# A change to a kernel

A Trainium2 kernel in raw Bass. Each change is traced through the code before it is run; then its result is given, and at the end why.

## The inputs

From the reference program:

~~~python
D_MODEL = 1024
BATCH = 1
SEQ = 256
DEPTH = 1
N_MEM = 256
A_HEADS = 8
A_HEAD_DIM = 64
A_WIDTH = A_HEADS * A_HEAD_DIM
IDX_HEADS = 8
IDX_DIM = 64
TOPK_MAX = 256
Q_BLOCK = 128
CONV_WIDTH = 512
CONV_K = 3
X_HEADS = 4
X_HEAD_DIM = D_MODEL // X_HEADS
D_FF = 2816
ROPE_THETA = 10000.0
EPS = 1e-6
SPLITS = (A_WIDTH, A_HEAD_DIM, A_HEAD_DIM, IDX_HEADS * IDX_DIM, IDX_DIM, IDX_HEADS,
          CONV_WIDTH, CONV_WIDTH, CONV_WIDTH, D_MODEL, D_MODEL)
IN_WIDTH = (A_WIDTH + 2 * A_HEAD_DIM + IDX_HEADS * IDX_DIM + IDX_DIM + IDX_HEADS
            + 3 * CONV_WIDTH + 2 * D_MODEL)
DEPTH_2 = 2
N_A_LAYERS = DEPTH_2 // 2
N_B_LAYERS = DEPTH_2 - N_A_LAYERS
HEAD_DIM = 64
RWKV_HEADS = D_MODEL // HEAD_DIM
D_DECAY_LORA = max(32, int(round(1.8 * D_MODEL ** 0.5 / 32)) * 32)
D_AAA_LORA = max(32, int(round(1.8 * D_MODEL ** 0.5 / 32)) * 32)
D_MV_LORA = max(32, int(round(1.3 * D_MODEL ** 0.5 / 32)) * 32)
GN_EPS = 64e-5
N_Q_HEADS = D_MODEL // HEAD_DIM
def setup_inputs(seed=0):
    out = dict(first_inputs(seed))
    for name, value in second_inputs(seed + 1).items():
        if name != "x":
            out[name + "_2"] = value
    return out
def setup_inputs(seed=0):
    import zlib
    import numpy as np
    out = dict(_drawn_inputs(seed))
    spreads = {}
    factors = {'ffn2_post_g': 3.524,
     'ln_mix_2': 4.888,
     'ln_mlp_2': 3.497,
     'a_w1_2': 8.0,
     'a_w2_2': 8.0,
     'a_a1_2': 4.767,
     'a_a2_2': 4.774,
     'a_gn_g_2': 30.122,
     'a_gn_b_2': 31.937,
     'kv_norm_2': 8.0,
     'k_gain_2': 8.0,
     'b_q_gain_2': 8.0,
     'b_sinks_2': 200.0}
    for name, (base, spread) in spreads.items():
        noise = np.random.default_rng([zlib.crc32(name.encode()), seed]).standard_normal(out[name].shape)
        drawn = base * np.exp(spread * noise) if base else spread * noise
        out[name] = __import__('jax').numpy.asarray(drawn.astype(out[name].dtype))
    for name, factor in factors.items():
        out[name] = (out[name] * factor).astype(out[name].dtype)
    return out
~~~

## The kernel

This version passes the check below. Parts that the changes do not touch are left out, as marked.

~~~python
from contextlib import ExitStack
import numpy as np
import concourse.bass as bass
from concourse import mybir
F32 = mybir.dt.float32
F32R = mybir.dt.float32r
U8 = mybir.dt.uint8
ALU = mybir.AluOpType
ACT = mybir.ActivationFunctionType
AX = mybir.AxisListType.X
P = 128
SEQ = 256
NT = SEQ // P
# ... lines 14 to 18 left out
DFF = 2816
# ... lines 20 to 36 left out
GAINS = {}
_at = 0
for _n, _rows in (("ffn1_pre", 8), ("mix_pre", 8), ("mem", 8), ("xattn_pre", 8), ("ffn2_pre", 8), ("ln_mix", 16),
# ... lines 40 to 46 left out
for _n, _w in (("ident", 128), ("cos", 64), ("sin", 64), ("causal", 384), ("invalid", 384), ("dist", 384), ("tri", 128),
# ... lines 48 to 50 left out
N_CONST = _at
LEVELS = 5
HALF = P // 2
def shape_constants():
    c = np.zeros((P, N_CONST), np.float32)
# ... lines 56 to 60 left out
    put("ident", eye)
# ... lines 62 to 85 left out
class Lane:
    def __init__(self, eng, results):
        self.e, self.results, self.reached, self.last = eng, results, {}, None
    def one(self, sem=None):
        sem = self.results if sem is None else sem
# ... lines 91 to 97 left out
        self.sem, self.before = sem, before
def stage(sem, n):
    return (sem.sem, sem.before + n) if isinstance(sem, Later) else (sem, n)
class Plan:
    def __init__(self):
        self.src, self.raw, self.split, self.raw_before, self.split_before, self.load_count = [], [], [], [], [], []
# ... lines 104 to 106 left out
    def add(self, src, slot=None):
        c = len(self.src)
        slot = self.next if slot is None else slot % SPLIT_SLOTS
        self.next = (slot + 1) % SPLIT_SLOTS
        raw = split = slot
        self.src.append(src)
        self.raw.append(raw)
        self.split.append(split)
        self.raw_before.append(self.raw_last.get(raw))
        self.split_before.append(self.split_last.get(split))
        self.raw_last[raw], self.split_last[split] = c, c
# ... lines 118 to 120 left out
def build(nc, a, out):
    with ExitStack() as ctx:
# ... lines 123 to 126 left out
        def sem(name):
            return ctx.enter_context(nc.semaphore(name))
# ... lines 129 to 134 left out
        XA, XB, MID = (xa_hi, xa_lo), (xb_hi, xb_lo), (mid_hi, mid_lo)
        h = sb("h", [P, NT, D])
        consts = sb("consts", [P, N_CONST])
# ... lines 138 to 146 left out
        def const(name):
            at, w = CONSTS[name]
            return consts[:, at:at + w]
        ident = const("ident")
# ... lines 151 to 157 left out
        consts_loaded, gains_ready, half_ready = sem("consts_loaded"), sem("gains_ready"), sem("half_ready")
        out_stored, levels_loaded = sem("out_stored"), sem("levels_loaded")
        plan = Plan()
        def load_chunk(sp, c):
            if plan.raw_before[c] is not None:
                sp.wait_ge(lo_done, plan.raw_before[c] + 1)
            s = plan.raw[c]
            for dst, src in plan.src[c](raw[:, s]):
                sp.dma_start(dst, src).then_inc(raw_loaded[s], 16)
        def two_rows(w, k, c0, n, wide=None):
            def src(slot):
                return [(slot[:, j, 0:n], w[(k + j) * P:(k + j + 1) * P, c0:c0 + n]) for j in range(2)]
            return src
        split_next = {"hi": 0, "lo": 0}
        def split_hi(A, upto):
            while split_next["hi"] < min(upto, len(plan.src)):
                c = split_next["hi"]
                split_hi_one(A, c, raw_loaded[plan.raw[c]], 32 * plan.load_count[c],
                             None if plan.split_before[c] is None else plan.split_before[c] + 1, plan.raw[c], plan.split[c])
                split_next["hi"] += 1
        def split_hi_one(A, c, loaded, loaded_n, used_n, r, s):
            A.e.wait_ge(loaded, loaded_n)
            if used_n is not None:
                A.e.wait_ge(chunk_used, used_n)
            A.e.activation(w_hi[:, s], raw[:, r], ACT.Copy).then_inc(hi_done, 1)
        def split_lo(V, upto):
            while split_next["lo"] < min(upto, len(plan.src)):
                c = split_next["lo"]
                split_lo_one(V, c, plan.raw[c], plan.split[c])
                split_next["lo"] += 1
# ... lines 188 to 190 left out
        def product(e, dst, x, k, t, s, j, c0, n, start, stop):
            xh, xl = x[0][:, k, t * P:(t + 1) * P], x[1][:, k, t * P:(t + 1) * P]
            wh, wl = w_hi[:, s, j, c0:c0 + n], w_lo[:, s, j, c0:c0 + n]
# ... lines 194 to 200 left out
        def ahead(layer, held):
            c = layer.end
            while c < len(plan.src) and (plan.split_before[c] is None or plan.split_before[c] < layer.end - held):
                c += 1
            return c
        class Product:
            def __init__(self, w, kts, blocks):
                self.blocks, self.kts, self.first = blocks, kts, []
                for c0, n in blocks:
                    self.first.append(len(plan.src))
                    for k in range(0, kts, 2):
                        plan.add(two_rows(w, k, c0, n))
                self.end = len(plan.src)
            def last(self, b):
                return self.first[b] + self.kts // 2
            def pe(self, T, b, x, dst, ready, free=None):
                if ready is not None:
                    T.e.wait_ge(*stage(*ready))
                if free is not None:
                    T.e.wait_ge(*stage(*free))
                n = self.blocks[b][1]
                for m in range(self.kts // 2):
                    c = self.first[b] + m
                    T.e.wait_ge(lo_done, c + 1)
                    for t in range(NT):
                        for j in range(2):
                            k = 2 * m + j
                            mm = product(T.e, dst(t)[:, 0:n], x, k, t, plan.split[c], j, 0, n, k == 0, k == self.kts - 1)
                    mm.then_inc(chunk_used, 1)
            def pe_token(self, T, b, t, x, dst, turn, ms):
                n = self.blocks[b][1]
                for m in ms:
                    c = self.first[b] + m
                    T.e.wait_ge(lo_done, c + 1)
                    T.e.wait_ge(*turn.column_at(t, 2 * m + 1))
                    for j in range(2):
                        k = 2 * m + j
                        mm = product(T.e, dst(t)[:, 0:n], x, k, t, plan.split[c], j, 0, n, k == 0, k == self.kts - 1)
# ... lines 239 to 246 left out
            def pe_by_token(self, T, b, x, dst, ready):
                T.e.wait_ge(*stage(*ready))
                n = self.blocks[b][1]
                for t in range(NT):
                    for m in range(self.kts // 2):
                        c = self.first[b] + m
                        T.e.wait_ge(lo_done, c + 1)
                        for j in range(2):
                            k = 2 * m + j
                            mm = product(T.e, dst(t)[:, 0:n], x, k, t, plan.split[c], j, 0, n, k == 0, k == self.kts - 1)
# ... lines 257 to 266 left out
        class Rms:
            squared, mean, ready = sem("norm_squared"), sem("norm_mean"), sem("norm_rstd")
# ... lines 269 to 272 left out
            def act(self, A, t, src, junk, ready):
                A.e.wait_ge(*ready)
# ... lines 275 to 278 left out
            def pool(self, G):
                G.e.wait_ge(half_ready, 1)
                for t in range(NT):
                    G.e.wait_ge(self.mean, NT * self.n + t + 1)
                    G.e.tensor_tensor(self.st[:, t:t + 1], self.st[:, t:t + 1], half[:, 0:1], ALU.pow).then_inc(*G.one(self.ready))
        class ToColumns:
# ... lines 285 to 296 left out
            def pe_token(self, T, t, src, ready):
                T.e.wait_ge(*ready)
                for g in range(2):
# ... lines 300 to 302 left out
                    for k in range(4):
                        mm = T.e.transpose(tp[:, g, k * P:(k + 1) * P], src(t)[:, (4 * g + k) * P:(4 * g + k + 1) * P], ident)
# ... lines 305 to 320 left out
            def pe(self, T, src, ready):
                T.e.wait_ge(*stage(*ready))
                for n in range(self.kts // 2):
                    if n >= 2:
                        T.e.wait_ge(*self.done_at(2 * (n - 1)))
                    for j in range(2):
                        for t in range(NT):
                            at = (2 * j + t) * P
                            mm = T.e.transpose(tp[:, n % 2, at:at + P], src(2 * n + j, t), ident)
                    mm.then_inc(*T.one(self.turned))
            def act(self, A, x, gain=None, free=None):
                if free is not None:
                    A.e.wait_ge(*free)
                for k in range(self.kts):
                    A.e.wait_ge(self.turned, self.turned0 + k // 2 + 1)
                    src = tp[:, (k // 2) % 2, (k % 2) * SEQ:(k % 2 + 1) * SEQ]
                    scale = 1.0 if gain is None else gains[:, gain + k:gain + k + 1]
                    A.e.activation(x[0][:, k, :], src, ACT.Copy, scale=scale).then_inc(*A.one(self.hi))
            def dve(self, V, x, gain=None):
                for k in range(self.kts):
                    V.e.wait_ge(self.hi, self.hi0 + 2 * (k // 2 + 1))
                    src = tp[:, (k // 2) % 2, (k % 2) * SEQ:(k % 2 + 1) * SEQ]
                    scale = 1.0 if gain is None else gains[:, gain + k:gain + k + 1]
                    V.e.scalar_tensor_tensor(x[1][:, k, :], src, scale, x[0][:, k, :].bitcast(F32), ALU.mult, ALU.subtract).then_inc(*V.one(self.done))
            def act_plain(self, A, x, gain):
                for k in range(self.kts):
                    A.e.wait_ge(self.turned, self.turned0 + k // 2 + 1)
                    src = tp[:, (k // 2) % 2, (k % 2) * SEQ:(k % 2 + 1) * SEQ]
                    scale = 1.0 if gain is None else gains[:, gain + k:gain + k + 1]
                    A.e.activation(x[:, k, :], src, ACT.Copy, scale=scale).then_inc(*A.one(self.done_plain))
        class PreNorm:
            scaled = sem("norm_scaled")
            def __init__(self, gain, scratch, x, deferred=False, second=None):
                self.rms, self.turn = Rms(), ToColumns(plain=x is None, by_token=deferred, sets=1 if second is None else 2)
                self.gain, self.scratch, self.x, self.deferred = gain, scratch, x, deferred
                self.targets = [(x, gain)] + ([] if second is None else [second])
            def act(self, A, src, ready, free=None, plain=None):
                for t in range(NT):
                    self.rms.act(A, t, src, self.junk(t), ready)
                if plain is None:
# ... lines 361 to 363 left out
            def dve(self, V, src, plain=False):
# ... lines 365 to 367 left out
                for t in range(NT):
                    V.e.wait_ge(self.rms.ready, NT * self.rms.n + t + 1)
                    V.e.tensor_scalar(rows(self.scratch)[:, t, :], src(t), self.rms.st[:, t:t + 1], None, ALU.mult).then_inc(*V.one(self.scaled))
                if not plain:
                    self.turn.dve(V, self.x, self.gain)
            def start(self, n):
# ... lines 374 to 383 stand in the diff
                split_hi(A, first + KT // 2)
                self.turn.act_token(A, 1, *self.targets)
                self.act_rms(A, ready)
# ... lines 387 to 396 stand in the diff
                split_lo(V, first + KT // 2)
                self.turn.dve_token(V, 1, *self.targets)
                for t in range(NT):
                    self.rms.dve(V, t)
            def rstd(self, t):
                return self.rms.st[:, t:t + 1]
            def rstd_ready(self):
                return self.rms.ready, NT * (self.rms.n + 1)
            def junk(self, t):
                return rows(self.scratch)[:, t, :]
            def pe(self, T):
                self.turn.pe(T, lambda k, t: rows(self.scratch)[:, t, k * P:(k + 1) * P], (self.scaled, NT * (self.n + 1)))
        class PostNorm:
# ... lines 410 to 416 left out
            def sp(self, sp, wait=None):
                if wait is not None:
                    sp.wait_ge(*wait)
                sp.dma_start(gain_b[self.b][:, :], self.g.partition_broadcast(P)).then_inc(self.gain_loaded, 16)
            def act(self, A, t, ready):
                self.rms.act(A, t, lambda t: acc[:, t, :], rows(self.scratch)[:, t, :], ready)
# ... lines 423 to 429 left out
            def dve_apply(self, V, t):
                V.e.wait_ge(self.rms.ready, NT * self.rms.n + t + 1)
# ... lines 432 to 439 left out
        class FeedForward:
# ... lines 441 to 443 left out
            def __init__(self, norm, up, gate, down, total, x, scratch):
                self.norm = norm
                self.gated = gate is not None
# ... lines 447 to 451 left out
                self.ups = KT // 2
                self.period = self.ups + self.tiles
                self.ring = 6 if self.gated else 4
                self.c0 = len(plan.src)
                self.base = plan.next
                for i in range(self.trips + 1):
                    if i < self.trips:
                        for m in range(self.ups):
                            plan.add(self.up_src(i, m), self.slot(m))
                    if i > 0:
                        for m in range(self.tiles):
                            plan.add(self.down_src(i - 1, m), self.slot(self.ups + m) if i < self.trips else self.base + self.ring + m)
# ... lines 464 to 484 left out
                    at = self.down[bass.ds(i * self.wide + m * P, P), :]
                    return [(slot[:, n, :], at[:, n * 512:(n + 1) * 512]) for n in range(2)]
                return src
            def start(self, i):
# ... lines 489 to 496 stand in the diff
                    for m in range(self.period):
                        s = self.slot(m)
                        c = base + m
                        sp.wait_ge(lo_done, c - self.ring + 1)
                        src = self.up_src(i, m) if m < self.ups else self.down_src(i - 1, m - self.ups)
                        for dst, at in src(raw[:, s]):
                            sp.dma_start(dst, at).then_inc(raw_loaded[s], 16)
                for c in range(self.end - self.tiles, self.end):
                    load_chunk(sp, c)
            def loads(self, i, m):
                one = self.start(1) + m
                return plan.load_count[one] + (i - 1) * (self.period // self.ring)
# ... lines 509 to 519 left out
            def act_middle(self, A, i):
                A.e.wait_ge(chunk_used, self.start(i) + self.ups)
                if isinstance(i, int) and i == 0:
                    A.e.wait_ge(self.norm.ready, NT * (self.norm.n + 1))
# ... lines 524 to 534 left out
            def dve_middle(self, V, i):
                if isinstance(i, int) and i == 0:
                    V.e.wait_ge(self.norm.ready, NT * (self.norm.n + 1))
# ... lines 538 to 551 left out
            def pe_up(self, T, i):
                if not (isinstance(i, int) and i == 0):
                    T.e.wait_ge(self.made, self.rows0 + NT * i)
                for m in range(self.ups):
# ... lines 556 to 561 left out
            def pe_up_token(self, T, i, t, ms, turn=None):
                for m in ms:
                    T.e.wait_ge(lo_done, self.start(i) + m + 1)
                    if turn is not None:
# ... lines 566 to 574 left out
            def pe_down_token(self, T, i, t):
                final = i == self.trips - 1
                for m in range(self.tiles):
                    c = self.end - self.tiles + m if final else self.start(i + 1) + self.ups + m
                    T.e.wait_ge(lo_done, c + 1)
                    for n in range(2):
                        mm = product(T.e, acc[:, t, n * 512:(n + 1) * 512], self.tail_mid(t) if final else MID, m, t, plan.split[c], n, 0, 512,
# ... lines 582 to 585 left out
            def pe_down(self, T, i, first):
                T.e.wait_ge(self.mid_cols, self.banks0 + self.banks * (i + 1))
                for m in range(self.tiles):
                    T.e.wait_ge(lo_done, self.start(i + 1) + self.ups + m + 1)
                    for t in range(NT):
                        for n in range(2):
                            mm = product(T.e, acc[:, t, n * 512:(n + 1) * 512], MID, m, t, self.slot(self.ups + m), n, 0, 512,
                                         first and m == 0, False)
                    mm.then_inc(chunk_used, 1)
            def pe_turn_token(self, T, t):
                T.e.wait_ge(self.made, self.rows0 + NT * (self.trips - 1) + t + 1)
                for k in range(self.tiles):
                    mm = T.e.transpose(tp[:, t, k * P:(k + 1) * P], self.mid_rows[:, t, k * P:(k + 1) * P], ident)
# ... lines 599 to 601 left out
            def pe_tail(self, T):
                i = self.trips - 1
                T.e.wait_ge(self.made, self.rows0 + NT * i)
                if self.gated:
                    self.pe_up_token(T, i, 0, range(self.ups)).then_inc(self.half_up, 1)
# ... lines 607 to 609 left out
                    self.pe_up_token(T, i, 1, range(self.ups))
# ... lines 611 to 625 left out
            def pe_turn(self, T, i):
# ... lines 627 to 629 left out
                for b in range(self.banks):
                    for j in range(2):
                        for t in range(NT):
                            at = (2 * b + j) * P
                            mm = T.e.transpose(tp[:, b, (2 * j + t) * P:(2 * j + t + 1) * P], self.mid_rows[:, t, at:at + P], ident)
                    mm.then_inc(self.mid_turned, 1)
            def pe(self, T, pre, h_ready, acc_free=None):
                pre.turn.pe_token(T, 0, h_rows, h_ready(0))
                self.pe_up_token(T, 0, 0, range(0, 3), pre.turn)
                pre.turn.pe_token(T, 1, h_rows, h_ready(1))
                self.pe_up_token(T, 0, 0, range(3, 4), pre.turn)
                self.pe_up_token(T, 0, 1, range(0, 4), pre.turn)
                self.pe_turn(T, 0)
                if acc_free is not None:
                    T.e.wait_ge(*acc_free)
                self.pe_up(T, 1)
                self.pe_down(T, 0, True)
                self.pe_turn(T, 1)
                with T.e.Fori(2, self.trips - 1) as i:
                    self.pe_up(T, i)
                    self.pe_down(T, i - 1, False)
                    self.pe_turn(T, i)
                self.pe_tail(T)
            def lane(self, L, upto, one, middle, out):
                upto(L, self.c0 + self.ups)
                middle(L, 0)
                upto(L, self.start(1) + self.ups)
                out(L, 0)
                upto(L, self.start(1) + self.period)
                middle(L, 1)
                with L.e.Fori(2, self.trips - 1) as i:
                    for m in range(self.ups):
                        one(L, i, m)
                    out(L, i - 1)
                    for m in range(self.ups, self.period):
                        one(L, i, m)
                    middle(L, i)
                for m in range(self.ups):
                    one(L, self.trips - 1, m)
                out(L, self.trips - 2)
                for m in range(self.ups, self.period):
# ... lines 671 to 682 left out
            def act(self, A, post=None):
                self.lane(A, split_hi, self.hi_one, self.act_middle, lambda L, i: self.turn_out(L, i, True))
# ... lines 685 to 687 left out
                if self.gated:
# ... lines 689 to 691 left out
                    split_hi(A, self.end)
                    A.e.wait_ge(chunk_used, self.start(i) + self.ups)
                    self.act_middle_token(A, i, 1)
                    split_hi(A, self.end + 1)
                    post.act(A, 0, acc_at(self, 0))
                    self.act_out_token(A, 1)
                    split_hi(A, self.end + 2)
                else:
                    A.e.wait_ge(chunk_used, self.start(i) + self.ups)
                    for t in range(NT):
                        self.act_middle_token(A, i, t)
                    split_hi(A, self.end - 2)
                    for t in range(NT):
                        self.act_out_token(A, t)
                    split_hi(A, self.end + 2)
            def dve(self, V, post=None):
                self.lane(V, split_lo, self.lo_one, self.dve_middle, lambda L, i: self.turn_out(L, i, False))
# ... lines 709 to 711 left out
                if self.gated:
                    self.dve_middle_token(V, i, 0)
                    self.dve_out_token(V, 0)
                    split_lo(V, self.end)
                    self.dve_middle_token(V, i, 1)
                    split_lo(V, self.end + 1)
                    post.dve_mean(V, 0)
                    self.dve_out_token(V, 1)
                    split_lo(V, self.end + 2)
                    post.dve_apply(V, 0)
                else:
                    for t in range(NT):
                        self.dve_middle_token(V, i, t)
                    split_lo(V, self.end - 2)
                    for t in range(NT):
                        self.dve_out_token(V, t)
                    split_lo(V, self.end + 2)
        x_loaded = sem("x_loaded")
        gains_loaded = sem("gains_loaded")
        gain_rows = [rows(7)[:, 0, 0:P], rows(7)[:, 0, P:2 * P]]
# ... lines 732 to 740 stand in the diff
                for name, v in vectors:
                    v = v.rearrange("a (k p) -> (a k) p", p=P)
                    at = GAINS[name]
                    sp.dma_start(gain_rows[0][at:at + v.shape[0], :], v).then_inc(gains_loaded, 16)
                at = GAINS["kv_norm"]
# ... lines 746 to 751 stand in the diff
                T.e.wait_ge(gains_loaded, 160)
                n = GAIN_SPLIT
                T.e.transpose(gp[:, 0, 0:n], gain_rows[0][0:n, :], ident[0:n, 0:n]).then_inc(*T.one(gains_turned))
                T.e.transpose(gp[:, 0, n:n + 48], gain_rows[1][0:48, :], ident[0:48, 0:48]).then_inc(*T.one(gains_turned))
# ... lines 756 to 758 left out
                A.e.activation(gains[:, 0:n], gp[:, 0, 0:n], ACT.Copy).then_inc(*A.one(gains_ready))
                A.e.activation(gains[:, GAINS["mu"]:GAINS["mu"] + 48], gp[:, 0, n:n + 48], ACT.Copy).then_inc(*A.one(gains_ready))
                A.e.wait_ge(*A.last)
            def dve(self, V):
                V.e.wait_ge(consts_loaded, 16)
# ... lines 764 to 769 stand in the diff
        setup = SetUp()
        def h_rows(t):
            return h[:, t, :]
        w = {n: a[n][0] for n in ("ffn1_w1", "ffn1_w3", "ffn1_w2", "w_in", "w_a_out", "w_b_out", "w_out", "xattn_w_q",
                                  "xattn_w_kv", "xattn_w_o", "ffn2_w1", "ffn2_w3", "ffn2_w2")}
        ffn1_pre = PreNorm(GAINS["ffn1_pre"], 6, XA, True)
        ffn1 = FeedForward(ffn1_pre.rms, w["ffn1_w1"], w["ffn1_w3"], w["ffn1_w2"], DFF, XA, 5)
        ffn1_post = PostNorm(a["ffn1_post_g"][0], 0.5, 6, 0)
        def flat(slot, at, n):
            return arena[slot][:, at:at + n]
        class Mix:
# ... lines 781 to 824 left out
            def sp(self, sp):
                for c in range(self.proj.first[0], self.yb.first[0]):
                    load_chunk(sp, c)
                self.post.sp(sp)
                for c in range(self.yb.first[0], self.out.end):
                    load_chunk(sp, c)
                xattn.sp_memory(sp)
# ... lines 832 to 840 left out
            def pe(self, T):
                self.proj.pe_first(T, 0, XA, self.bank(0), self.pre.turn, ffn1_post.h_at)
# ... lines 843 to 846 left out
                for n in range(5):
                    if n >= 2:
                        T.e.wait_ge(self.columns, n - 1)
                    for j in range(2):
                        slot, at = srcs[2 * n + j]
                        for t in range(NT):
                            mm = T.e.transpose(tp[:, n % 2, (2 * j + t) * P:(2 * j + t + 1) * P], rows(slot)[:, t, at:at + P], ident)
                    mm.then_inc(*T.one(self.turned))
                T.e.wait_ge(self.m_rows, NT)
                for n in range(2):
                    T.e.wait_ge(self.columns, 4 + n)
                    for j in range(2):
                        for t in range(NT):
                            at = (2 * n + j) * P
                            mm = T.e.transpose(tp[:, (n + 1) % 2, (2 * j + t) * P:(2 * j + t + 1) * P], self.m_row[:, t, at:at + P], ident)
# ... lines 862 to 875 left out
                for n in range(2):
                    T.e.wait_ge(self.m_cols, n + 1)
                    for j in range(2):
                        for t in range(NT):
                            at = (2 * n + j) * P
                            mm = T.e.transpose(tp[:, (n + 1) % 2, (2 * j + t) * P:(2 * j + t + 1) * P], self.gate_b[:, t, at:at + P], ident)
# ... lines 882 to 902 left out
                for t in range(NT):
                    T.e.wait_ge(self.normed, t + 1)
                    for c in range(t + 1):
                        for g in range(2):
                            if n >= 2:
                                T.e.wait_ge(self.p_columns, n - 1)
                            for j in range(4):
                                mm = T.e.transpose(tp[:, n % 2, j * P:(j + 1) * P], self.logits[t][:, 4 * g + j, c * P:(c + 1) * P], ident)
# ... lines 911 to 927 left out
            def act_take(self, A, b, dst, func=ACT.Copy):
                split_hi(A, self.proj.last(b) + 5)
# ... lines 930 to 932 left out
            def act(self, A):
                A.e.wait_ge(*self.pre.rstd_ready())
                self.act_take(A, 0, lambda t: rows(0)[:, t, 0:512])
                split_hi(A, self.proj.last(1) + 5)
# ... lines 937 to 940 left out
                split_hi(A, self.proj.last(2) + 5)
# ... lines 942 to 968 left out
                split_hi(A, self.proj.last(7) + 6)
                for t in range(NT):
# ... lines 971 to 974 left out
                    split_hi(A, self.proj.last(8) + 4 * t)
# ... lines 976 to 987 left out
                split_hi(A, self.ya.end + 4)
                self.merge.act(A, XA)
                split_hi(A, self.out.end + 4)
# ... lines 991 to 993 left out
            def dve(self, V):
                split_lo(V, self.proj.last(2) + 5)
                V.e.wait_ge(self.taken, 6)
                n_rope = 0
                for slot, c0, heads in ((0, 0, 9), (0, 640, 6), (1, 0, 3)):
                    for t in range(NT):
                        x = rows(slot)[:, t, c0:c0 + heads * HD].rearrange("p (h d) -> p h d", h=heads)
# ... lines 1001 to 1009 left out
                    split_lo(V, split_next["lo"] + 2)
# ... lines 1011 to 1014 left out
                split_lo(V, self.proj.last(4) + 5)
# ... lines 1016 to 1019 left out
                split_lo(V, self.proj.last(5) + 5)
# ... lines 1021 to 1043 left out
                for t in range(NT):
# ... lines 1045 to 1049 left out
                    for m in range(TOPK // 8):
                        if m % 2:
                            split_lo(V, min(split_next["lo"] + 1, self.proj.last(7) + 5))
# ... lines 1053 to 1069 left out
                split_lo(V, self.proj.last(7) + 5)
# ... lines 1071 to 1081 left out
                split_lo(V, self.proj.last(7) + 6)
                V.e.wait_ge(self.yb_hi, 1)
                V.e.tensor_tensor(XB[1][:, 4:8, :], self.yb_cols, XB[0][:, 4:8, :].bitcast(F32), ALU.subtract).then_inc(*V.one(self.yb_done))
                for t in range(NT):
                    split_lo(V, self.proj.last(8) + 4 * t)
# ... lines 1087 to 1091 left out
                split_lo(V, self.proj.last(9) + 5)
# ... lines 1093 to 1096 left out
                split_lo(V, self.ya.end + 4)
# ... lines 1098 to 1114 left out
                split_lo(V, self.out.end + 4)
# ... lines 1116 to 1120 left out
        class MemoryAttention:
# ... lines 1122 to 1142 left out
            def sp(self, sp):
                for c in range(self.kv.first[0], self.kv.end):
                    load_chunk(sp, c)
                self.post.sp(sp, ffn1_post.freed)
                for c in range(self.q.first[0], self.out.end):
                    load_chunk(sp, c)
# ... lines 1149 to 1159 left out
            def pe(self, T):
                for b in range(2):
                    self.q.pe(T, b, XA, lambda t: acc[:, t, b * 512:(b + 1) * 512], self.pre.turn.complete(), (self.kv_taken, 6 + 2 * b))
                self.q_turn.pe(T, lambda k, t: rows(6)[:, t, k * P:(k + 1) * P], (self.q_taken, 4))
                T.e.wait_ge(*self.q_turn.complete())
                n = 0
                for t in range(NT):
                    for g in range(2):
                        if n >= 2:
                            T.e.wait_ge(*stage(self.exped, 2 * (n - 1)))
                        for e in range(2):
                            head = 2 * g + e
                            for j in range(2):
                                mm = T.e.matmul(gp[:, g, e * SEQ:(e + 1) * SEQ], cols(4)[:, 2 * head + j, t * P:(t + 1) * P],
                                                cols(2)[:, 2 * head + j, :], start=j == 0, stop=j == 1)
                        mm.then_inc(*T.one(self.logit))
                        n += 1
                T.e.wait_ge(*stage(self.normed, NT))
                for head in range(X_HEADS):
                    if head >= 2:
                        T.e.wait_ge(*stage(self.p_columns, head - 1))
                    for c in range(2):
                        for t in range(NT):
                            mm = T.e.transpose(tp[:, head % 2, (2 * c + t) * P:(2 * c + t + 1) * P], self.probs[:, t, head, c * P:(c + 1) * P], ident)
                    mm.then_inc(*T.one(self.p_turned))
                for head in range(X_HEADS):
                    T.e.wait_ge(*stage(self.p_columns, head + 1))
                    if head >= 2:
                        T.e.wait_ge(*stage(self.o_done, head - 1))
                    for j in range(2):
                        for c in range(2):
                            mm = T.e.matmul(gp[:, head % 2, j * SEQ:(j + 1) * SEQ], rows(3)[:, c, head * XHD + j * P:head * XHD + (j + 1) * P],
                                            self.p_cols[:, c, head, :], start=c == 0, stop=c == 1)
                    mm.then_inc(*T.one(self.o))
                self.out.pe(T, 0, XB, lambda t: acc[:, t, 0:512], (self.o_done, X_HEADS))
                self.out.pe_by_token(T, 1, XB, lambda t: acc[:, t, 512:1024], (self.o_done, X_HEADS))
            def take_kv(self, A, b):
                split_hi(A, self.kv.last(b) + 4)
# ... lines 1198 to 1200 left out
            def act(self, A):
# ... lines 1202 to 1210 left out
                for b in range(2):
                    split_hi(A, self.q.last(b) + 4)
# ... lines 1213 to 1232 left out
                split_hi(A, ahead(self.out, 4))
            def dve(self, V):
                split_lo(V, self.kv.last(1))
                for t in range(NT):
                    self.pre.rms.dve(V, t)
                split_lo(V, self.kv.last(2) + 2)
                for t in range(NT):
                    self.pre.turn.dve_token(V, t, *self.pre.targets)
                split_lo(V, self.q.end + 4)
# ... lines 1242 to 1260 left out
                split_lo(V, ahead(self.out, 4))
# ... lines 1262 to 1273 left out
        class TimeMix:
            R, K, V, W, A, G = range(6)
            GROUPS = R_HEADS // 4
            def __init__(self):
# ... lines 1278 to 1316 left out
                early = plan.raw[self.out.first[0] + 4]
                spare = lambda first, n: raw[:, first:first + n].rearrange("p r j c -> p (r j c)")
                by_head = lambda x: x.rearrange("p (m s) -> p m s", m=4)
                late, mid = plan.raw[self.out.first[0]], plan.raw[self.out.first[0] + 2]
# ... lines 1321 to 1339 left out
            def sp(self, sp):
                ahead = self.out.first[0] + 4
                second = self.prods[2].first[1]
                for c in range(self.prods[0].first[0], self.prods[0].end):
                    load_chunk(sp, c)
                self.bias(sp, 1, 0, a["a_w0_2"][0], xattn.post.freed)
                self.bias(sp, 2, 1, a["a_a0_2"][0], ffn2_post.freed)
                for c in range(self.prods[0].end, second):
                    load_chunk(sp, c)
                self.bias(sp, 3, 0, a["a_k_k_2"][0], (self.w_in, NT))
                for c in range(second, self.prods[2].end):
                    load_chunk(sp, c)
                self.bias(sp, 4, 0, a["a_r_k_2"][0].rearrange("h d -> (h d)"), (self.kk_raw, NT))
                self.bias(sp, 5, 1, a["a_k_a_2"][0], (self.a_in, NT))
                for c in range(self.prods[2].end, ahead):
                    load_chunk(sp, c)
                sp.wait_ge(self.y_done, self.GROUPS)
                sp.dma_start(self.gn_gain, a["a_gn_g_2"][0].partition_broadcast(P)).then_inc(self.g2_loaded, 16)
                sp.dma_start(self.gn_shift, a["a_gn_b_2"][0].partition_broadcast(P)).then_inc(self.g2_loaded, 16)
                sp.wait_ge(self.g2_loaded, 32)
                sp.wait_ge(self.y_done, 2 * self.GROUPS - 2)
                sp.dma_start(flat(1, 0, 1024), a["a_g2_2"][0][0:128, :]).then_inc(self.g2_loaded, 16)
                sp.dma_start(flat(1, 1024, 1024)[0:32, :], a["a_g2_2"][0][128:160, :]).then_inc(self.g2_loaded, 16)
                sp.wait_ge(self.y_done, 2 * self.GROUPS)
                for c in range(ahead, self.out.end):
                    load_chunk(sp, c)
# ... lines 1366 to 1447 left out
            def pe_lora(self, T, dst, weights, ready):
                T.e.wait_ge(self.mixed, ready)
# ... lines 1450 to 1592 left out
            def pe_columns(self, T, u):
# ... lines 1594 to 1597 left out
                for j in range(2):
                    bank = self.stream_banks(s)[2 + j]
                    for n, slot in enumerate((7, 4, 2, 5)):
                        mm = T.e.transpose(bank[:, n * P:(n + 1) * P], self.pair_rows(slot, t, g, j), ident)
# ... lines 1602 to 1743 left out
            def act_columns(self, A, u):
                s, i, t, g = self.place(u)
                if i == 1:
                    A.e.wait_ge(lo_done, self.out.first[0] + 4)
# ... lines 1748 to 1771 left out
            def act_core(self, A):
                A.e.wait_ge(self.rows_ready, NT)
                A.e.wait_ge(self.r_rows, NT)
                A.e.wait_ge(lo_done, self.out.first[0])
# ... lines 1776 to 1843 left out
            def dve_core(self, V):
                V.e.wait_ge(lo_done, self.out.first[0] + 4)
# ... lines 1846 to 1880 left out
            def act_out(self, A):
                A.e.wait_ge(self.centred, 1)
                A.e.activation(rows(4)[:, 1, :], rows(7)[:, 1, :], ACT.Square).then_inc(*A.one(self.squared))
                split_hi(A, self.out.first[0] + 5)
                self.turn.act(A, XA)
                split_hi(A, ahead(self.out, 4))
# ... lines 1887 to 1922 left out
            def dve_out(self, V):
# ... lines 1924 to 1944 left out
                split_lo(V, self.out.first[0] + 5)
                self.turn.dve(V, XA)
                split_lo(V, ahead(self.out, 4))
# ... lines 1948 to 1951 left out
        class WindowAttention:
# ... lines 1953 to 1983 left out
            def sp(self, sp):
                for dst, src in ((self.sinks, a["b_sinks_2"][0]), (self.k_gain, a["k_gain_2"]), (self.q_gain, a["b_q_gain_2"][0])):
                    sp.dma_start(dst, src.partition_broadcast(P)).then_inc(self.loaded, 16)
                for c in range(self.q[0].first[0], self.out.end):
                    load_chunk(sp, c)
# ... lines 1989 to 1997 left out
            def pe(self, T):
                self.q[0].pe_first(T, 0, XA, lambda t: acc[:, t, 0:512], self.pre.turn, mlp1_add.h_at)
                self.kv.pe(T, 0, XB, lambda t: gp[:, t, :], self.pre.turn.complete())
                self.q[1].pe(T, 0, XA, lambda t: acc[:, t, 512:1024], self.pre.turn.complete())
                self.k_turn.pe(T, lambda k, t: self.k_twice[:, t, k].rearrange("p c d -> p (c d)"), (self.k_rows, NT))
                T.e.wait_ge(*self.k_turn.complete())
                self.q_turn.pe(T, lambda k, t: rows(2)[:, t, k * P:(k + 1) * P], (self.q_rows, NT))
                T.e.wait_ge(*self.q_turn.complete())
                n = 0
                for t in range(NT):
                    keys = self.KEYS[t]
                    for heads in self.TOGETHER:
                        if n >= 4:
                            T.e.wait_ge(*stage(self.biased, 2 * (n - 3)))
                        for j, head in enumerate(heads):
                            part = slice((head % 2) * HD, (head % 2 + 1) * HD)
                            mm = T.e.matmul(self.pbank(n)[:, j * keys:(j + 1) * keys], cols(3)[part, head // 2, t * P:(t + 1) * P],
                                            self.k_cols[part, head // self.PER_KV, 0:keys], start=True, stop=True)
                        mm.then_inc(*T.one(self.logit))
                        n += 1
                n = 0
                for t in range(NT):
                    T.e.wait_ge(*stage(self.normed, 2 * (t + 1)))
                    for c in range(t + 1):
                        for g in range(4):
                            if n >= 2:
                                T.e.wait_ge(*stage(self.p_cols, n - 1))
                            for j in range(4):
                                mm = T.e.transpose(tp[:, n % 2, j * P:(j + 1) * P], self.logit_rows(t, 4 * g + j)[:, c * P:(c + 1) * P], ident)
                            mm.then_inc(*T.one(self.p_turned))
                            n += 1
                for t in range(NT):
                    T.e.wait_ge(*stage(self.p_cols, 4 if t == 0 else 12))
                    for kv in range(2):
                        for e in range(2):
                            dst = self.obank(t, kv)[e * HD:(e + 1) * HD, :].rearrange("p (h q) -> p h q", h=4)
                            for c in range(t + 1):
                                mm = T.e.matmul(dst, self.kv_rows[:, c, P + kv * HD:P + (kv + 1) * HD],
                                                self.p_col[t, c][:, kv * 8 + e:kv * 8 + 8:2, :], start=c == 0, stop=c == t)
                        mm.then_inc(*T.one(self.o))
                self.out.pe(T, 0, XB, lambda t: acc[:, t, 0:512], (self.o_done, 4))
                self.out.pe_by_token(T, 1, XB, lambda t: acc[:, t, 512:1024], (self.o_done, 4))
            def act_take_q(self, A, b):
                split_hi(A, self.q[b].end + 4)
# ... lines 2042 to 2045 left out
            def act(self, A):
                A.e.wait_ge(*self.pre.rstd_ready())
                self.act_take_q(A, 0)
                split_hi(A, self.kv.end + 4)
# ... lines 2050 to 2077 left out
                split_hi(A, ahead(self.out, 4))
            def dve(self, V):
                hd = lambda x: x.rearrange("p (h d) -> p h d", d=HD)
                split_lo(V, self.kv.end + 4)
# ... lines 2082 to 2098 left out
                split_lo(V, self.q[1].end + 4)
# ... lines 2100 to 2154 left out
                split_lo(V, ahead(self.out, 4))
# ... lines 2156 to 2159 left out
        pres = [ffn1_pre, mix.pre, xattn.mem_pre, xattn.pre, ffn2_pre, tmix.pre, mlp1_pre, window.pre, mlp2_pre]
        posts = [ffn1_post, mix.post, xattn.post, ffn2_post]
        norms = [ffn1_pre, ffn1_post, mix.pre, xattn.mem_pre, mix.post, xattn.pre, xattn.post, ffn2_pre, ffn2_post, tmix.pre,
                 mlp1_pre, window.pre, mlp2_pre]
        turns = [ffn1_pre.turn, mix.pre.turn, mix.merge, xattn.mem_pre.turn, xattn.k_turn, xattn.pre.turn, xattn.q_turn,
                 ffn2_pre.turn, tmix.pre.turn, tmix.turn, mlp1_pre.turn, window.pre.turn, window.k_turn,
                 window.q_turn, mlp2_pre.turn]
        layers = [ffn1, ffn2, mlp1, mlp2]
        token0_users += [ffn1, xattn.out, ffn2, tmix.out, mlp1, window.out, mlp2]
# ... lines 2169 to 2175 left out
            x.start(turns[:n])
        for n, x in enumerate(layers):
            x.start_counts(layers[:n])
        block = ctx.enter_context(nc.Block())
# ... lines 2180 to 2187 stand in the diff
            tmix.sp_lora(sp)
            ffn2.sp(sp)
            tmix.sp(sp)
            mlp1.sp(sp)
            window.sp(sp)
# ... lines 2193 to 2198 left out
        def _(pool):
            G = Lane(pool, pool_results)
            setup.pool(G)
            ffn1_pre.pool(G)
            ffn1_post.pool(G)
# ... lines 2204 to 2210 left out
            tmix.pool(G)
            mlp1_pre.pool(G)
            window.pool(G)
            mlp2_pre.pool(G)
        @block.scalar
# ... lines 2216 to 2223 stand in the diff
            ffn2_pre.act_deferred(A, xattn.post.h_at, ffn2.c0, lambda: xattn.post.act(A, 0, acc_at(xattn.out, 0)),
                                  lambda: xattn.post.act(A, 1, acc_at(xattn.out, 1)))
            ffn2.act(A, ffn2_post)
            ffn2_post.act(A, 1, acc_at(ffn2, 1))
            split_hi(A, ffn2.end + 4)
# ... lines 2229 to 2232 left out
            mlp1_pre.act_deferred(A, tmix.add.h_at, mlp1.c0)
            mlp1.act(A)
            window.pre.act_deferred(A, mlp1_add.h_at, mlp1.end)
            window.act(A)
            mlp2_pre.act_deferred(A, window.add.h_at, mlp2.c0)
            mlp2.act(A)
            split_hi(A, mlp2.end)
        @block.vector
# ... lines 2241 to 2247 stand in the diff
            mix.dve(V)
            xattn.dve(V)
            ffn2_pre.dve_deferred(V, ffn2.c0, lambda: xattn.post.dve(V, 0), lambda: xattn.post.dve(V, 1))
            ffn2.dve(V, ffn2_post)
# ... lines 2252 to 2256 left out
            mlp1_pre.dve_deferred(V, mlp1.c0, lambda: tmix.add.dve(V, 0, tmix.out), lambda: tmix.add.dve(V, 1, tmix.out))
            mlp1.dve(V)
            window.pre.dve_deferred(V, mlp1.end, lambda: mlp1_add.dve(V, 0, mlp1), lambda: mlp1_add.dve(V, 1, mlp1))
            window.dve(V)
            mlp2_pre.dve_deferred(V, mlp2.c0, lambda: window.add.dve(V, 0, window.out), lambda: window.add.dve(V, 1, window.out))
            mlp2.dve(V)
            split_lo(V, mlp2.end)
            for t in range(NT):
                mlp2_add.dve(V, t, mlp2)
        @block.tensor
# ... lines 2267 to 2273 stand in the diff
            ffn2.pe(T, ffn2_pre, xattn.post.h_at, xattn.post.freed)
            tmix.pe_mixed(T)
            tmix.pe_rows(T)
            tmix.pe_core(T)
# ... lines 2278 to 2287 left out
def kernel(**inputs):
# ... lines 2289 to 2291 left out
    consts, levels = shape_constants()
    arrays = {n: np.ascontiguousarray(inputs[n]) for n in _INS}
    arrays["consts"], arrays["levels"] = consts, levels
# ... lines 2295 to 2299 left out
~~~

## The check

Each version is built for the chip and then run in the instruction-level simulator with its race detector on. The run must end, and the outputs must be finite and agree with the reference within bounds. A version can fail by a data race, a semaphore race, a deadlock, NaN or inf, wrong values, a read of memory that it has not written, or a refusal by the build. The simulator fills memory that was never written with NaN and refuses most reads of bytes that still belong to an earlier tile.

## Change 1, to the kernel above

~~~diff
--- before.py
+++ after.py
@@ -374,10 +374,10 @@
                 self.n = n
             def pool(self, G):
                 self.rms.pool(G)
-            def act_deferred(self, A, ready, first, before0=None, before1=None):
+            def act_deferred(self, A, ready, first, before0=None, before1=None, split=3):
                 if before0 is not None:
                     before0()
-                split_hi(A, first + 3)
+                split_hi(A, first + split)
                 if before1 is not None:
                     before1()
                 self.turn.act_token(A, 0, *self.targets)
@@ -387,10 +387,10 @@
             def act_rms(self, A, ready):
                 for t in range(NT):
                     self.rms.act(A, t, h_rows, self.junk(t), ready(t))
-            def dve_deferred(self, V, first, before0=None, before1=None):
+            def dve_deferred(self, V, first, before0=None, before1=None, split=3):
                 if before0 is not None:
                     before0()
-                split_lo(V, first + 3)
+                split_lo(V, first + split)
                 self.turn.dve_token(V, 0, *self.targets)
                 if before1 is not None:
                     before1()
@@ -489,8 +489,16 @@
                 if isinstance(i, int) and i == 0:
                     return self.c0
                 return self.c0 + self.ups + (i - 1) * self.period
-            def sp(self, sp, upto_hook=None):
-                for c in range(self.c0, self.c0 + self.ups + self.period):
+            def sp(self, sp, second=None, third=None):
+                for c in range(self.c0, self.c0 + 2):
+                    load_chunk(sp, c)
+                if second is not None:
+                    second()
+                for c in range(self.c0 + 2, self.c0 + self.ups + 2):
+                    load_chunk(sp, c)
+                if third is not None:
+                    third()
+                for c in range(self.c0 + self.ups + 2, self.c0 + self.ups + self.period):
                     load_chunk(sp, c)
                 with sp.Fori(2, self.trips) as i:
                     base = self.start(i)
@@ -732,9 +740,7 @@
         gains_turned = sem("gains_turned")
         class SetUp:
             def sp(self, sp):
-                for t in range(NT):
-                    sp.dma_start(h[:, t, :], a["x"][0, t * P:(t + 1) * P, :]).then_inc(x_loaded, 16)
-                sp.dma_start(consts[:, :], a["consts"]).then_inc(consts_loaded, 16)
+                sp.dma_start(ident, a["consts"][:, 0:P]).then_inc(consts_loaded, 16)
                 vectors = [("ffn1_pre", a["ffn1_pre_g"]), ("mix_pre", a["mix_pre_g"]), ("mem", a["mem_g"]),
                            ("xattn_pre", a["xattn_pre_g"]), ("ffn2_pre", a["ffn2_pre_g"]), ("ln_mix", a["ln_mix_2"]),
                            ("ln_mlp", a["ln_mlp_2"]), ("conv", a["conv_w"][0])]
@@ -746,6 +752,11 @@
                 sp.dma_start(gain_rows[0][at:at + 8, :], a["kv_norm_2"].rearrange("(k p) -> k p", p=P)).then_inc(gains_loaded, 16)
                 sp.dma_start(gain_rows[1][0:48, :], a["a_mu_2"][0].rearrange("a (k p) -> (a k) p", p=P)).then_inc(gains_loaded, 16)
                 self.n = 16 * (len(vectors) + 2)
+                self.rows_in(sp, 0)
+            def rows_in(self, sp, t):
+                sp.dma_start(h[:, t, :], a["x"][0, t * P:(t + 1) * P, :]).then_inc(x_loaded, 16)
+            def sp_rest(self, sp):
+                sp.dma_start(consts[:, P:N_CONST], a["consts"][:, P:N_CONST]).then_inc(consts_loaded, 16)
                 sp.dma_start(flat(0, 0, 2 * (LEVELS + 1) * HALF), a["levels"]).then_inc(levels_loaded, 16)
             def pe(self, T):
                 T.e.wait_ge(consts_loaded, 16)
@@ -764,6 +775,7 @@
                 V.e.wait_ge(gains_ready, 2)
             def dve_levels(self, V):
                 V.e.wait_ge(levels_loaded, 16)
+                V.e.wait_ge(consts_loaded, 32)
                 V.e.tensor_copy(levels[:, :, :, :].rearrange("p a l s -> p (a l s)"), flat(0, 0, 2 * (LEVELS + 1) * HALF)).then_inc(*V.one())
             def pool(self, G):
                 G.e.memset(half[:, :], -0.5).then_inc(*G.one(half_ready))
@@ -2180,8 +2192,7 @@
         @block.sync
         def _(sp):
             setup.sp(sp)
-            ffn1_post.sp(sp)
-            ffn1.sp(sp)
+            ffn1.sp(sp, lambda: setup.rows_in(sp, 1), lambda: (setup.sp_rest(sp), ffn1_post.sp(sp)))
             mix.sp(sp)
             xattn.sp(sp)
             ffn2_post.sp(sp, mix.post.freed)
@@ -2216,8 +2227,9 @@
         def _(act):
             A = Lane(act, act_results)
             setup.act(A)
-            ffn1_pre.act_deferred(A, lambda t: (x_loaded, 32), ffn1.c0)
+            ffn1_pre.act_deferred(A, lambda t: (x_loaded, 16 * (t + 1)), ffn1.c0, split=1)
             ffn1.act(A, ffn1_post)
+            A.e.wait_ge(consts_loaded, 32)
             mix.pre.act_deferred(A, ffn1_post.h_at, ffn1.end, None, lambda: ffn1_post.act(A, 1, acc_at(ffn1, 1)))
             mix.act(A)
             xattn.act(A)
@@ -2241,7 +2253,7 @@
         def _(dve):
             V = Lane(dve, dve_results)
             setup.dve(V)
-            ffn1_pre.dve_deferred(V, ffn1.c0)
+            ffn1_pre.dve_deferred(V, ffn1.c0, split=1)
             setup.dve_levels(V)
             ffn1.dve(V, ffn1_post)
             mix.pre.dve_deferred(V, ffn1.end, None, lambda: ffn1_post.dve(V, 1))
@@ -2267,7 +2279,8 @@
         def _(pe):
             T = Lane(pe, pe_results)
             setup.pe(T)
-            ffn1.pe(T, ffn1_pre, lambda t: (x_loaded, 32))
+            ffn1.pe(T, ffn1_pre, lambda t: (x_loaded, 16 * (t + 1)))
+            T.e.wait_ge(consts_loaded, 32)
             mix.pe(T)
             xattn.pe_memory(T)
             xattn.pe(T)
~~~

### Trace

1. Hunks in order.
- `act_deferred` / `dve_deferred`: new argument `split=3`; it changes how many chunks are split before token 0 (`w_hi`, `w_lo`, `hi_done`, `lo_done`).
- `FeedForward.sp`: the prologue loop over chunks is cut in three with hooks `second` and `third` (`raw`, `raw_loaded`).
- `SetUp.sp`: the x loads and the full consts load are removed; only `ident` is loaded, +16 on `consts_loaded`.
- `SetUp.sp` end: `rows_in(sp, 0)`; new `rows_in` (h, `x_loaded` +16) and `sp_rest` (consts from P on, `consts_loaded` +16, then levels into slot 0).
- `dve_levels`: adds a wait on `consts_loaded` 32.
- Sync block: `ffn1.sp` gets row 1 as `second`, and rest plus `ffn1_post.sp` as `third`.
- Scalar block: ready becomes `(x_loaded, 16 * (t + 1))`, `split=1`, and a wait on consts 32 after `ffn1.act`.
- Vector block: `split=1`.
- Tensor block: the same per-token ready, and a wait on consts 32 after `ffn1.pe`.

2. Prologue coverage. `self.ups = KT // 2`, with D = 1024 giving KT = 8 and ups = 4. `self.ring = 6` when gated. The `period` is ups + tiles; `tiles` is set in left-out lines. The three ranges are c0..c0+1, c0+2..c0+5 and c0+6..c0+4+period-1. Their union equals the old range `c0 .. c0+ups+period` provided period is at least 2, which holds since ups alone is 4. Other layers pass no hooks, so they issue the same loads in the same order.

3. Could SP stall before it issues something that others need? `load_chunk` waits only where `plan.raw_before[c] is not None`. ffn1 is the first layer, so c0 and c0+1 have no predecessor. Row 1 is therefore issued without any wait. For trip 0 the slots are slot(0..3). Trip 1 begins with `self.slot(m)` for m = 0, 1, the same slots again, so c0+4 waits `lo_done` 1 and c0+5 waits `lo_done` 2. Chunk c0 is split low by `split_lo(V, first + 1)`. Chunk c0+1 is split by `split_lo(V, first + KT // 2)`, after `dve_token(V, 0)`. That needs token 0's transposes, which need `x_loaded` 16, the ident and the gains, all issued earlier. No cycle appears.

4. Does the reduced split starve PE? `pe_up_token(T, 0, 0, range(0, 3), pre.turn)` wants `lo_done` up to 3. DVE does chunk 0, token 0's columns, then up to chunk 4. Token 0's columns come from `pe_token(T, 0, ...)`, which PE issues before those products. ACT does `split_hi(first + 1)`, `act_token` 0, then `split_hi` to 4. Chunks 2 and 3 are loaded after row 1 with no wait. This advances.

5. `consts_loaded` now has two increments, with waits at 16 and 32. Can the second DMA help meet a wait for 16? `sp_rest` is issued after SP's wait for `lo_done` 2. DVE reaches its first split only after `setup.dve`, whose lines include `V.e.wait_ge(consts_loaded, 16)` and `V.e.wait_ge(gains_ready, 2)`. `gains_ready` 2 comes from ACT after PE's transposes, and PE issues those after its own `T.e.wait_ge(consts_loaded, 16)`. Thus every printed wait at 16 is past before the second increment is issued, and the ident DMA has landed in full. The waits at 32 need all of both. This semaphore is sound in the printed lines.

6. Is `ident` at columns 0 to P? The table starts with `("ident", 128)`; its offset reset is in left-out lines, yet `N_CONST = _at` and the first position make 0 the reading. The remaining columns P..N_CONST are first read after waits on 32: `dve_levels` on DVE, the added wait on ACT before `mix.pre`, and the one on PE before `mix.pe`. Pool reads of consts, if any, are in left-out lines.

7. Now `x_loaded`. The increments are `rows_in(sp, 0)` at the end of `SetUp.sp` and `rows_in(sp, 1)` as `second`. Between them SP runs only `load_chunk` c0 and c0+1: four `dma_start` calls, none with a wait (step 3). Hence both row DMAs may be in flight together on one semaphore. The waits: PE's `pre.turn.pe_token(T, 0, h_rows, h_ready(0))` does `T.e.wait_ge(x_loaded, 16)` and then transposes `h[:, 0, :]`. ACT's `act_rms` waits 16 for t = 0 and squares the same rows.

8. Question: does 16 mean that row block 0 has landed? Each DMA has 128 partitions, so k = 16 engines each post +1. The Trainium skill (DMA: Bandwidth & Descriptors) says that completion is not FIFO per issuing engine, and that two DMAs in flight sharing one semaphore can fill each other's count, leaving stale partitions behind a passed wait. With 10 engines done on block 0 and 6 of those also done on block 1, the semaphore reads 16 while 6 engines' partitions of block 0 are still missing. The wait at 16 can be met by different increments.

9. Could some other wait close it? PE waits `gains_loaded` 160 before transposing gains; those DMAs precede block 0 and say nothing about its completion. The wait on `raw_loaded` for c0 is ACT's, and PE has learned nothing from it when it waits for `x_loaded` 16. SP itself never waits on `x_loaded`. Before this change both readers asked for 32, the full sum, where the mixing is harmless. Elsewhere the kernel puts `sp.wait_ge(self.g2_loaded, 32)` between two batches on one semaphore; nothing alike stands between the row loads. The suspicion stands.

10. Levels: `flat(0, ...)` is now written after `lo_done` 2 and read by `dve_levels` after `levels_loaded` 16, which has a single increment. DVE reaches that after both tokens' columns, having issued the increments that SP's `lo_done` waits need. The gain rows lie in slot 7, another slot. `ffn1_post.sp` carries no wait and its gain buffer is first read at the end of ffn1. Operands and shapes are all legal.

11. Weighing: the only fault found is the intermediate wait `x_loaded >= 16` with two unordered DMAs incrementing that semaphore. It is met at the first token, before any other changed access matters. The missing bytes of `h[:, 0, :]` are a consequence; the primary fault is the ambiguous count. The forecast is that the race detector reports a semaphore race on `x_loaded`.

Verdict before the run: it fails with a semaphore race (chance of passing: 10 in 100).

### Result

The version failed with a semaphore race.

~~~text
SemaphoreRace: PE (I-5249) waits for semaphore $139 x_loaded >= 16, which can be met by SP (I-63) (incremented it to 16) and also by SP (I-68) (incremented it to 32): on hardware the wait may pass after either.
~~~

## Trying a fix

Step 8 found this: PE (I-5249) waits for `x_loaded` >= 16, which the row loads I-63 and I-68 from SP can both meet. Each token needs its own count, so one semaphore per row block keeps both loads in flight; an SP wait between them would not.

~~~diff
--- before.py
+++ after.py
@@ -735,5 +735,5 @@
                         self.dve_out_token(V, t)
                     split_lo(V, self.end + 2)
-        x_loaded = sem("x_loaded")
+        x_loaded = [sem("x_loaded_0"), sem("x_loaded_1")]
         gains_loaded = sem("gains_loaded")
         gain_rows = [rows(7)[:, 0, 0:P], rows(7)[:, 0, P:2 * P]]
@@ -755,5 +755,5 @@
                 self.rows_in(sp, 0)
             def rows_in(self, sp, t):
-                sp.dma_start(h[:, t, :], a["x"][0, t * P:(t + 1) * P, :]).then_inc(x_loaded, 16)
+                sp.dma_start(h[:, t, :], a["x"][0, t * P:(t + 1) * P, :]).then_inc(x_loaded[t], 16)
             def sp_rest(self, sp):
                 sp.dma_start(consts[:, P:N_CONST], a["consts"][:, P:N_CONST]).then_inc(consts_loaded, 16)
@@ -2228,5 +2228,5 @@
             A = Lane(act, act_results)
             setup.act(A)
-            ffn1_pre.act_deferred(A, lambda t: (x_loaded, 16 * (t + 1)), ffn1.c0, split=1)
+            ffn1_pre.act_deferred(A, lambda t: (x_loaded[t], 16), ffn1.c0, split=1)
             ffn1.act(A, ffn1_post)
             A.e.wait_ge(consts_loaded, 32)
@@ -2280,5 +2280,5 @@
             T = Lane(pe, pe_results)
             setup.pe(T)
-            ffn1.pe(T, ffn1_pre, lambda t: (x_loaded, 16 * (t + 1)))
+            ffn1.pe(T, ffn1_pre, lambda t: (x_loaded[t], 16))
             T.e.wait_ge(consts_loaded, 32)
             mix.pe(T)
~~~

Each semaphore now has one DMA that raises it, so a count of 16 names one row block in full. PE and ACT wait on the block that they read. One more semaphore is taken. The remaining risks are a left-out user of `x_loaded` and a second fault around `consts_loaded`, whose second increment follows the printed waits at 16. Passing looks likely. Chance of passing: 82 in 100.

The patched version passed the check.

The run confirms that with one semaphore per row block the check reports no further fault; the patched version was not run on a chip. The patch cures the fault and adds no order between the two row loads, which can still overlap. It gives up no part of the change and costs one more semaphore. Since `x_loaded` is now a list, both waits must name one of its entries, so the scalar-block edit belongs to the patch; the run does not show that ACT's wait was itself at fault.

## Why change 1 failed

The deciding rule is in the Trainium skill's page on DMA (DMA: Bandwidth & Descriptors): while two DMAs in flight share one semaphore, each can fill the other's count, so a partial count does not say which transfer has landed. Here the increments of I-68 are ordered neither after PE's wait for 16 nor after the increments of I-63 that this wait counts. Before the change, the readers waited for 32, the full sum of both row loads, so the mixing did no harm.

A chip could be harmed: PE could read partitions of token block 0 that have not landed. The page reports such stale partitions on trn2; for this kernel it is not run.

The trace in hindsight. Steps 7 and 8 decided it. The four `dma_start` calls counted in step 7 agree with the four ids between those of the two row loads. Recounted: 10 + 6 = 16 increments, and (8 + 2) × 16 = 160 for the gains. Step 9 goes too far for ACT. `act_deferred` calls `act_rms` only after `self.turn.act_token(A, 1, *self.targets)`, which takes token 1's transposes, and PE makes those after its wait for `x_loaded` 32. The body of `act_token` is left out, but if it waits for them, both row loads have landed before ACT squares `h[:, 0, :]`. The exposed reader is PE, so the verdict is unchanged.

The closure of `consts_loaded` in step 5 holds on the printed lines: SP waits for `lo_done` 2 before `sp_rest`, after every printed wait at 16. The failing run stopped at `x_loaded` and did not test it; the patched version keeps these lines and passed. Step 6 rested on a left-out offset, with any Pool reads of the constants unseen, and step 10 on the unseen use of the gain buffer. The check of the patched version reported nothing on either.

To carry over. When a wait for the full sum of several DMAs on one semaphore is split into waits for partial sums, check for each partial wait that every increment it does not count is ordered after that wait, as for `consts_loaded` here, or after the increments that it counts, for example by a wait of the issuing queue between the DMAs. If neither holds, and the waiting engine has not already learned that all these transfers landed, add such an order, give each transfer its own semaphore or wait for the full sum.
